# A change to a kernel

A Trainium2 kernel in raw Bass. Each change is traced through the code before it is run; then its result is given, and at the end why.

## The inputs

From the reference program:

~~~python
D_MODEL = 1024
BATCH = 1
SEQ = 512
DEPTH = 1
CHUNK = 64
Q_BLOCK = 128
ROPE_THETA = 10000.0
NORM_EPS = 1e-6
DA_HEADS = 8
DA_HEAD_DIM = 64
DA_V_DIM = 2 * DA_HEAD_DIM
DA_QK_WIDTH = DA_HEADS * 2 * DA_HEAD_DIM
DA_V_WIDTH = DA_HEADS * DA_V_DIM
ML_HEADS = 4
ML_INNER = 2 * D_MODEL
ML_HEAD_DIM = ML_INNER // ML_HEADS
ML_CONV = 4
ML_QKV_BLOCK = 4
MEM_LEN = 256
CA_HEADS = 4
CA_HEAD_DIM = D_MODEL // CA_HEADS
CA_WIDTH = CA_HEADS * CA_HEAD_DIM
N_BRANCH = 3
IN_SIZES = (DA_QK_WIDTH, DA_QK_WIDTH, DA_V_WIDTH, ML_INNER, ML_INNER, CA_WIDTH, N_BRANCH * D_MODEL)
IN_WIDTH = DA_QK_WIDTH * 2 + DA_V_WIDTH + ML_INNER * 2 + CA_WIDTH + N_BRANCH * D_MODEL
N_EXPERTS = 32
TOP_K = 4
D_FF = D_MODEL
SWIGLU_LIMIT = 7.0
SWIGLU_ALPHA = 1.702
kernel_name = 'hybrid_diffattn_mlstm_memxattn_moe_block'
~~~

The reference program's inputs, by name, type and shape:

~~~text
x: float32 [1, 512, 1024]
mem: float32 [1, 256, 1024]
attn_norm_g: float32 [1, 1024]
w_in: float32 [1, 1024, 11264]
b_gate: float32 [1, 3072]
da_q_norm_g: float32 [1, 64]
da_k_norm_g: float32 [1, 64]
da_lambda_q1: float32 [1, 64]
da_lambda_k1: float32 [1, 64]
da_lambda_q2: float32 [1, 64]
da_lambda_k2: float32 [1, 64]
da_subln_g: float32 [1, 128]
ml_conv_w: float32 [1, 4, 2048]
ml_conv_b: float32 [1, 2048]
ml_wq: float32 [1, 512, 4, 4]
ml_wk: float32 [1, 512, 4, 4]
ml_wv: float32 [1, 512, 4, 4]
ml_w_if: float32 [1, 6144, 8]
ml_b_if: float32 [1, 8]
ml_out_norm_g: float32 [1, 2048]
ml_skip: float32 [1, 2048]
mem_norm_g: float32 [1, 1024]
ca_w_kv: float32 [1, 1024, 2048]
ca_q_norm_g: float32 [1, 256]
ca_k_norm_g: float32 [1, 256]
w_branch_da: float32 [1, 1024, 1024]
w_branch_ml: float32 [1, 2048, 1024]
w_branch_ca: float32 [1, 1024, 1024]
w_out: float32 [1, 1024, 1024]
ffn_norm_g: float32 [1, 1024]
router_w: float32 [1, 1024, 32]
router_b: float32 [1, 32]
w_gate_up: float32 [1, 32, 1024, 2048]
b_gate_up: float32 [1, 32, 2048]
w_down: float32 [1, 32, 1024, 1024]
b_down: float32 [1, 32, 1024]
~~~

## The kernel

This version passes the check below. Parts that the changes do not touch are left out, as marked.

~~~python
import math
from contextlib import ExitStack
import numpy as np
import concourse.bass as bass
from concourse import mybir
F32 = mybir.dt.float32
I32 = mybir.dt.int32
R32 = mybir.dt.float32r
ALU = mybir.AluOpType
ACT = mybir.ActivationFunctionType
AX = mybir.AxisListType.X
ds = bass.ds
P = 128
D = 1024
S = 512
# ... lines 16 to 24 left out
NE, TOPK, FF = 32, 4, 1024
# ... lines 26 to 39 left out
COLS = {}
def _cols(layout):
    at = 0
    for name, n in layout:
        COLS[name] = (at, n)
        at += n
    return at
# ... lines 47 to 59 left out
class Core:
    def __init__(self, nc, ctx, A):
        self.nc, self.ctx, self.A = nc, ctx, A
# ... lines 63 to 68 left out
        self.chains = {e: nc.alloc_semaphore(f"{e}_steps") for e in ("dve", "act", "pool")}
# ... lines 70 to 73 left out
    def rounded(self, name, t, n=None, at=0):
        n = n or int(np.prod(t.shape[1:]))
        return self.nc.alloc_sbuf_tensor_at(name, [P, n], R32, offset=self.base[t.name] + 4 * at)
    def place(self, name, n, at, dt=F32, parts=P):
        t = self.nc.alloc_sbuf_tensor_at(name, [parts, n], dt, offset=at)
        self.base[t.name] = at
        return t
    def sem(self, name):
        self.sems.append(self.nc.alloc_semaphore(name))
# ... lines 83 to 87 left out
    def col(self, name, i=0, n=1):
        at = COLS[name][0]
        return self.cols[:, at + i:at + i + n]
# ... lines 91 to 101 left out
def refill(K, sp, q, i):
    sp.dma_start(K.wraw[:, i, :], K.A["w_units"][ds(q * 4 + i, 1)].rearrange("o p n -> (o p) n")).then_inc(K.s_unit[i], 16)
# ... lines 104 to 111 left out
    nc, A = K.nc, K.A
# ... lines 113 to 119 left out
    K.s_prep_lo, K.s_tab = s_lo, s_tab
# ... lines 121 to 150 left out
    K.mem_scaled, K.mem_turned = mem_scaled, mem_turned
    K.mem_hi = lambda act, k: keep_hi(act, KT + k)
    K.mem_lo = lambda dve, k: keep_lo(dve, KT + k)
# ... lines 154 to 234 left out
def stage_da(K, ctx):
    nc, A = K.nc, K.A
    sb = lambda n, s: K.sb("da_" + n, s, ctx=ctx)
    slab, s_w = K.da_slab, K.s_daw
# ... lines 239 to 273 left out
    def _(sp):
        for i in range(4):
            refill(K, sp, 0, i)
        with sp.Fori(1, NH // 2) as hp:
            for par in range(2):
                sp.wait_ge(s_proj, (hp * 2 + (par - 1)) * TT)
                sp.dma_start(slab[par][:], A["w_qkv"][ds(hp * 2 + par, 1)].rearrange("o p k n -> (o p) k n")
                             ).then_inc(s_w[par], 16)
# ... lines 282 to 414 left out
    def _(act):
# ... lines 416 to 433 left out
        def keep_y(h):
            act.wait_ge(s_yT, START + h + 1)
            y = K.y_daT[:, h * S:(h + 1) * S] if isinstance(h, int) else K.y_daT[:, ds(h * S, S)]
# ... lines 437 to 444 left out
        def slab_hi(n, par, i):
            if i == 0:
                act.wait_ge(s_w[par], 16 if isinstance(n, int) else (n - par) * 8 + 16)
# ... lines 448 to 613 left out
def stage_ca(K, ctx):
    nc, A = K.nc, K.A
# ... lines 616 to 637 left out
    K.s_ca_x, K.s_ca_y, K.s_ca_yk = s_xu, s_y, s_yk
# ... lines 639 to 848 left out
    def _(dve):
# ... lines 850 to 882 left out
        def keep_y(n):
            for j in range(4):
                dve.wait_ge(s_y, 4 * n + j + 1)
                nc.vector.tensor_copy(K.y_caT[:, ds((4 * n + j) * S, S)], yb[j % 2][:]).then_inc(s_yk, 1)
# ... lines 887 to 914 left out
def stage_ml(K, ctx):
    nc, A = K.nc, K.A
# ... lines 917 to 962 left out
    at = {what: n for n, what in enumerate(order)}
    def user(u):
        u -= QX * 4
        return at[("x", u)] if u < NX else at[("z", (u - NX) // CT, (u - NX) % CT)]
# ... lines 967 to 972 left out
    K.s_ml_pjk, K.n_ml_pj, K.s_ml_y, K.s_ml_u = s_pjk, len(order), s_y, s_u
# ... lines 974 to 988 left out
    def _(pe):
        def slot(what):
            n = at[what]
# ... lines 992 to 1045 left out
        def scores(h, j):
            if j == 0:
                pe.wait_ge(s_pjk, at[("kq", h, CT - 1)] + 1)
# ... lines 1049 to 1140 left out
    def _(act):
        def took(what):
            if at[what] < AHEAD:
                return xb[at[what]][:]
            act.wait_ge(s_pj, at[what] + 1 - AHEAD)
            return pj[at[what] % 2][:]
# ... lines 1147 to 1230 left out
    def _(pool):
# ... lines 1232 to 1247 left out
        for h in range(MLH):
# ... lines 1249 to 1258 left out
            for c in range(CT if h + 1 < MLH else 2):
                pool.wait_ge(s_u, h * CT + c + 1)
                pool.wait_ge(s_pjk, at[("z", h, c)] + 1)
# ... lines 1262 to 1265 left out
    def _(dve):
# ... lines 1267 to 1374 left out
        dve.wait_ge(s_pjk, at[("z", MLH - 1, CT - 1)] + 1)
# ... lines 1376 to 1381 left out
def stage_mix(K, ctx):
    nc, A = K.nc, K.A
# ... lines 1384 to 1396 left out
    YDA, YCA, YML, MIX = 0, 8, 16, 32
    place = {YDA: (K.y_daT[:], K.rounded("mix_da_lo", K.y_daT), yH[:, 0:KT * S]),
             YCA: (K.y_caT[:], K.rounded("mix_ca_lo", K.y_caT), yH[:, KT * S:]),
             YML: (K.xcT[:], K.rounded("mix_ml_lo", K.xcT), yH[:]),
             MIX: (mixT[:], K.rounded("mix_lo_mix", mixT), mixH[:])}
    def tile_hi(kind, k):
        src, _, hi = place[kind]
        at = ds(k * S, S)
        nc.scalar.activation(hi[:, at], src[:, at], ACT.Copy).then_inc(s_acast, 1)
    def tile_lo(dve, kind, k):
        src, lo, hi = place[kind]
        at = ds(k * S, S)
        dve.wait_ge(s_acast, kind + k + 1)
        nc.vector.tensor_tensor(lo[:, at], src[:, at], hi[:, at].bitcast(F32),
# ... lines 1411 to 1413 left out
    wxh, wxl, wx = yH[:, 0:KT * S], place[YCA][1], K.y_caT[:]
    hn = K.place("rt_hn", TT * D, K.base[yH.name] + 4 * KT * S)[:].rearrange("p (t d) -> p t d", t=TT)
    r0 = K.base[K.xcT.name]
    rt = lambda name, at, n, dt=F32, parts=P: K.place("rt_" + name, n, r0 + 4 * at, dt, parts)
    hnT = [rt(f"hnT{i}", i * D, D) for i in range(2)]
    G = [rt(f"spots{h}", at, 8 * P, R32)[:].rearrange("p (k t r) -> p k t r", k=TOPK, t=2) for h, at in enumerate((4096, 0))]
# ... lines 1420 to 1425 left out
    K.combT, K.bdn = rt("combT", 4096, S, R32, 3 * NE), rt("bdn_split", 5120, D, R32, 3 * NE)
# ... lines 1427 to 1430 left out
    top, at8, names = (rt(n, 7040 + i * 32, TT * 8, dt)[:].rearrange("p (t m) -> p t m", t=TT) for i, (n, dt) in enumerate(
# ... lines 1432 to 1435 left out
    row, rowl, ex = (rt(n, 7856 + i * 16, 16)[:].rearrange("p (k t) -> p k t", k=TOPK)
                     for i, n in enumerate(("row", "rowl", "ex")))
    ss, rs, den, tokf = (rt(n, 7904 + i * 8, m) for i, (n, m) in enumerate(
        (("ss", TT), ("rs", TT), ("den", TT), ("tokf", TT))))
    cnt, nbk, off, lim = (rt(n, 7952 + i * 8, m, parts=NE) for i, (n, m) in enumerate(
# ... lines 1441 to 1443 left out
    keys, above, seated = (rt(n, 8056 + i * NE, NE, parts=NE) for i, n in enumerate(("keys", "above", "seated")))
    key, rank, less = (rt(n, 8152 + 8 * i, 1, parts=NE) for i, n in enumerate(("key", "rank", "less")))
    (s_wx, s_xhi, s_xlo, s_c, s_ss, s_rs, s_hn, s_hd, s_tr, s_trk, s_lg, s_ind, s_pos, s_ex, s_exd, s_rw, s_oh, s_li,
     s_first, s_nb, s_off, s_cb, s_cbT, s_b1, s_bh, s_mhi, s_mlo, s_seat, s_seated, s_rg, s_tk, s_ls, s_dh, s_dl, s_ch) = (K.sem("rt_" + n) for n in (
         "out_units", "out_units_hi", "out_units_lo", "const", "sumsq", "rstd", "hn", "hn_stored", "hnT", "hnT_kept",
         "logits", "chosen", "places", "shifted", "exp", "told", "spots", "listed", "first", "blocks", "offsets",
         "shares", "sharesT", "bias_up", "bias_hi", "moe_hi", "moe_lo", "seat", "seated", "router_gain", "told_tokens",
# ... lines 1451 to 1456 left out
    wide4 = wide[:].rearrange("p (k t e) -> p k t e", k=TOPK, t=TT)
    share = K.rec[:].bitcast(F32).rearrange("p (t k f) -> p k t f", t=TT, k=TOPK)[:, :, :, 2]
    lb, pb = K.banks[0:3:2], K.banks[1:6:4]
    block = K.block
    @block.sync
    def _(sp):
        def pairs(q):
            for i in range(RING):
                sp.wait_ge(s_y if i % 2 else s_g, q * 2 + (i // 2 - 1))
                refill(K, sp, q + Q0, i)
        with sp.Fori(1, CA0 // RING + 1) as q:
            pairs(q)
        sp.wait_ge(s_y, KT)
        sp.dma_start(h1, A["x"].rearrange("(t p) d -> p t d", p=P)).then_inc(s_x, 16)
        with sp.Fori(CA0 // RING + 1, ML0 // RING + 1) as q:
            pairs(q)
        sp.wait_ge(s_y, 2 * KT)
        sp.dma_start(wx.rearrange("p (u n) -> p u n", u=4),
                     A["w_units"][4 * Q0 + OUT0 + 4:4 * Q0 + OUT0 + 8].rearrange("u p n -> p u n")).then_inc(s_wx, 16)
        with sp.Fori(0, 2) as it:
            for u in range(12):
                s = it * 4 + u // 3
                if u % 3 == 1:
                    sp.wait_ge(s_half, s + 1)
                else:
                    sp.wait_ge(s_y if u % 3 else s_g, s + (2 * KT + 1))
                refill(K, sp, *unit(it * 3 + (ML0 // RING + 1 + Q0), u))
        for dst, name in ((braw[0:NE, :], "b_gu"), (braw[NE:2 * NE, :], "b_gu"), (gf[:], "g_ffn"), (rw[:], "rw"),
                          (rbias[:], "rb"), (eb[:], "eb"), (tri[:], "tri"), (iota[:], "iota"),
                          (tokf[:], "tokf"), (lim[:], "lim"), (bdn[0:NE, :], "b_dn"), (bdn[NE:2 * NE, :], "b_dn"),
# ... lines 1487 to 1502 stand in the diff
            pe.wait_ge(K.s_wlo, q * 4 + (Q0 * 4 + i + 1))
            for k in range(KT):
                if ready is not None:
                    pe.wait_ge(s_asplit, ready + k + 1)
                w = slice(k * P, (k + 1) * P)
                x = slice((k0 + k) * S, (k0 + k + 1) * S)
                wl, xl = wlo[:, i, w], lo[:, x]
                nc.tensor.matmul(bank[:], whi[:, i, w], hi[:, x], start=(k0 + k == 0), stop=False)
                nc.tensor.matmul(bank[:], whi[:, i, w], xl, start=False, stop=False)
                mm = nc.tensor.matmul(bank[:], wl, hi[:, x], start=False, stop=(k0 + k == depth - 1))
            return mm
        def step(s, par, q, off, kind, depth, ready_y=None):
            pe.wait_ge(s_sg, START - 1 + s)
            mm = product(gb[par], *unit(q, off), xH, xL, 0, KT)
            mm.then_inc(s_g, 1)
            pe.wait_ge(s_m, START - 1 + s)
            _, lo, hi = place[kind]
            for n in range(depth // KT):
                r = None if ready_y is None or (depth > KT and n == 0) else ready_y + n * KT
                mm = product(yb[par], *unit(q, off + 1 + n), hi, lo, n * KT, depth, r)
                if n + 1 < depth // KT:
                    mm.then_inc(s_half, 1)
            mm.then_inc(s_y, 1)
        pe.wait_ge(K.s_ml_pjk, K.n_ml_pj)
        for i in range(2):
            step(i, i, 0, 2 * i, YDA, KT, YDA if i == 0 else None)
        with pe.Fori(1, KT // 2) as it:
            for i in range(2):
                step(it * 2 + i, i, it, 2 * i, YDA, KT)
        pe.wait_ge(s_asplit, YML)
# ... lines 1533 to 1540 left out
        def out(bank, t, j, wh, wl):
            for k in range(2):
                a = slice((2 * j + k) * S + t * P, (2 * j + k) * S + (t + 1) * P)
                w = slice(k * 512, (k + 1) * 512)
                ml = place[MIX][1][:, a]
# ... lines 1546 to 1639 left out
    def _(act):
        chain = Chain(act, K.chains["act"])
        def sigmoid(s, par, col):
            act.wait_ge(s_sg, START - 1 + s)
            chain(nc.scalar.activation(bg[par][:], K.col("b_gate", 0, 24)[:, ds(col, 1)], ACT.Copy))
# ... lines 1645 to 1661 left out
        act.wait_ge(s_y, 2 * KT)
        for k in range(KT, 2 * KT):
            tile_hi(YML, k)
        with act.Fori(0, 2) as it:
            for i in range(4):
                for n in range(3):
                    unit_hi(K, act, *unit(it * 3 + (ML0 // RING + Q0), 3 * i + 2 + n))
                sigmoid(it * 4 + (2 * KT + i), i % 2, it * 4 + (2 * KT + i))
                act.wait_ge(s_add, START + KT + it * 4 + (i + 1))
                tile_hi(MIX, it * 4 + i)
            chain.restart()
        for g in range(2, 4):
            unit_hi(K, act, *unit(OUT0 // RING + Q0, g))
        act.wait_ge(s_y, 3 * KT)
        act.wait_ge(s_wx, 16)
        for u in range(4):
            w = slice(u * 1024, (u + 1) * 1024)
            nc.scalar.activation(wxh[:, w], wx[:, w], ACT.Copy).then_inc(s_xhi, 1)
        act.wait_ge(s_b1, 1)
        nc.scalar.activation(K.moe_bias[0:64, :], braw[:], ACT.Copy).then_inc(s_bh, 1)
        nc.scalar.activation(bdt[NE:2 * NE, :], bdn[NE:2 * NE, :], ACT.Copy).then_inc(s_dh, 1)
        for i in (0, 2):
            nc.scalar.activation(K.bdn[i * NE:(i + 1) * NE, :], bdn[i * NE:(i + 1) * NE, :], ACT.Copy)
        def keep_hnT(t):
            act.wait_ge(s_tr, t + 1)
            if t == 1:
                act.wait_ge(s_dl, 1)
            if t >= 2:
                act.wait_ge(s_lg, t - 1)
            for i in range(2):
# ... lines 1692 to 1698 stand in the diff
            act.wait_ge(s_h, TT + t + 1)
            nc.scalar.activation(hn[:, t, :], h1[:, t, :], ACT.Square, accum_out=ss[:, t:t + 1]).then_inc(s_ss, 1)
            if 0 < t < 3:
                keep_hnT(t - 1)
            if t < 3:
                moe_hi(t)
            if t == 2:
                keep_hnT(2)
        keep_hnT(3)
        for h in range(2):
            act.wait_ge(s_ex, h + 1)
            nc.scalar.activation(ex[:, :, H[h]], ex[:, :, H[h]], ACT.Exp).then_inc(s_exd, 1)
            if h == 0:
                moe_hi(3)
        act.wait_ge(s_cbT, 1)
        nc.scalar.activation(K.combT[:], K.banks[4][0:3 * NE, :], ACT.Copy).then_inc(s_ch, 1)
    @block.gpsimd
    def _(pool):
        for used in (s_sg, s_m, s_add):
            pool.sem_inc(used, START)
        chain = Chain(pool, K.chains["pool"])
        pool.wait_ge(s_m, START + 3 * KT)
        pool.wait_ge(s_add, START + 2 * KT)
        chain(nc.gpsimd.memset(K.moe_bias[64:P, :].bitcast(F32), 0.0))
        chain(nc.gpsimd.memset(K.moe_Xg[:], 0.0))
        pool.wait_ge(s_c, CONSTS)
        rw3 = rw[:].rearrange("p (k e) -> p k e", k=KT)
        nc.gpsimd.tensor_tensor(rw3, rw3, K.col("g_ffn", 0, KT).unsqueeze(2).broadcast_to([P, KT, NE]), ALU.mult).then_inc(s_rg, 1)
        nc.gpsimd.tensor_copy(K.moe_sel[0][:], K.moe_pick[:, 0:1].broadcast_to([P, P]))
        for t in range(TT):
# ... lines 1729 to 1732 left out
        nc.gpsimd.indirect_dma_start(K.moe_Xg[:], None, K.hn_d, bass.IndirectOffsetOnAxis(ap=K.first[:, 0, 0:1], axis=0),
                                     bounds_check=S - 1, oob_is_err=False).then_inc(K.s_Xg, 16)
        pool.sem_inc(K.s_LG, 1)
# ... lines 1736 to 1743 left out
    def _(dve):
        chain = Chain(dve, K.chains["dve"])
        def combine(s, par, c, branch):
            dve.wait_ge(s_sg, START + 1 + s)
            dve.wait_ge(s_y, s + 1)
            cols = mixT[:, ds(c * S, S)]
# ... lines 1750 to 1787 left out
        def moe_lo(u):
            dve.wait_ge(s_mhi, u + 1)
            nc.vector.tensor_tensor(K.moe_lo[u][:], K.moe_raw[u][:], K.moe_hi[u][:].bitcast(F32),
# ... lines 1791 to 1846 left out
        for t in range(TT - 1):
            add(1, t)
            if t:
                moe_lo(t - 1)
# ... lines 1851 to 1872 left out
        chain(nc.vector.tensor_copy(cnt[:], K.banks[2][0:NE, 0:1]))
        chain(nc.vector.scalar_tensor_tensor(key[:], cnt[:], 64.0, tiec, ALU.mult, ALU.add))
        chain(nc.vector.tensor_scalar(above[:], keys[:], key[:], None, ALU.is_gt))
        chain(nc.vector.tensor_reduce(rank[:], above[:], AX, ALU.add))
        nc.vector.tensor_scalar(seated[:], seat, rank[:], None, ALU.is_equal).then_inc(s_seat, 1)
        chain(nc.vector.tensor_scalar(less[:], rank[:], NBIG - 0.5, float(P - NS), ALU.is_gt, ALU.mult))
        nc.vector.tensor_scalar(K.orec[:].rearrange("p (b f) -> p b f", f=2)[:, :, 1], orow, less[:], None, ALU.subtract)
        chain(nc.vector.tensor_tensor(cnt[:], cnt[:], less[:], ALU.add))
        chain(nc.vector.tensor_tensor(lim[:], cnt[:].broadcast_to([NE, 3]), lim[:], ALU.is_gt))
        nc.vector.tensor_reduce(nbk[:], lim[:], AX, ALU.add).then_inc(s_nb, 1)
        chain(nc.vector.tensor_tensor(wide4, oh, b_k(b_t(eb[:], TT), TT), ALU.mult))
        chain(nc.vector.tensor_reduce(rowl, wide4, AX, ALU.add))
        chain(nc.vector.tensor_tensor(rowl, rowl, row, ALU.add))
        nc.vector.tensor_copy(K.idx[:], rowl.rearrange("p k t -> p (k t)"))
        dve.wait_ge(s_off, 1)
        chain(nc.vector.tensor_copy(off[:], K.banks[5][0:NE, 0:1]))
        chain(nc.vector.tensor_scalar(lim[:], lim[:], -float(FAR), float(FAR), ALU.mult, ALU.add))
        for b in range(3):
            chain(nc.vector.tensor_scalar(lim[:, b:b + 1], lim[:, b:b + 1], off[:], float(b), ALU.add, ALU.add))
        nc.vector.tensor_copy(K.nover[:], K.banks[5][0:1, 8:9])
        dve.wait_ge(s_seated, 1)
        nc.vector.tensor_copy(K.order[:], K.banks[6][0:1, 0:NE])
        dve.wait_ge(s_ls, 1)
        nc.vector.tensor_copy(into(2).bitcast(F32), K.banks[7][:, 0:NE]).then_inc(s_first, 1)
        dve.wait_ge(s_ch, 1)
        nc.vector.tensor_tensor(K.combT[2 * NE:3 * NE, :], K.banks[4][2 * NE:3 * NE, :], K.combT[2 * NE:3 * NE, :].bitcast(F32),
                                ALU.subtract)
        nc.vector.tensor_copy(K.oidx[:], lim[:])
        chain.restart()
@staged
def stage_moe(K, ctx):
# ... lines 1904 to 1910 stand in the diff
    fold, onto = K.place("moe_fold", HF, b0 + 8 * FF + 8 * HF), K.place("moe_onto", NS, b0 + 8 * FF + 12 * HF)
    aTh, aTl = K.place("moe_aTh", FF, b1, R32), K.place("moe_aTl", FF, b1 + 4 * FF, R32)
    XTh = [K.place("moe_XTh0", KT * P, b1 + 8 * FF, R32), K.rounded("moe_XTh1", K.y_daT, KT * P, 0)]
    XTl = [K.place("moe_XTl0", KT * P, b1 + 12 * FF, R32), K.rounded("moe_XTl1", K.y_daT, KT * P, KT * P)]
    Xg, LG = K.moe_Xg, K.moe_LG
    sel = K.moe_sel
    h1 = K.h1.rearrange("p (t d) -> p t d", t=TT)
    LS, LO_list = (sb(n, [P, 4], I32) for n in ("LS", "LO"))
    Hb, Yb, Tb = K.banks[0:4], K.banks[4:6], K.banks[6:8]
    (s_hi, s_lo, s_use, s_LS, s_XT, s_XTh, s_XTl, s_sel, s_sg, s_cl, s_a, s_aT, s_aTh, s_aTl,
     s_ys, s_sc, s_LO, s_bd, s_h1, s_fk, s_fd, s_fc, s_yt, s_yw) = (K.sem("moe_" + n) for n in (
         "unit_hi", "unit_lo", "unit_used", "list_late", "XT", "XT_hi", "XT_lo", "bias_row",
         "silu", "up_clipped", "a", "aT", "aT_hi", "aT_lo", "y", "scattered", "over_list", "bias_down", "h1", "to_fold", "folded", "fold_const", "y_rest", "y_weighed"))
    CAPPED = ALPHA * LIMIT / (1.0 + math.exp(-ALPHA * LIMIT))
    DOWN = range(4, 8)
    B = 12 * NE + 4
    ORDER = (0, 1, 2, 3, 8, 9, 10, 11, 4, 5, 6, 7)
    LAST = (6, 7, 4, 5)
    def count(n, pos):
        if isinstance(n, int) and n == 0:
            return pos + 5 if pos < 4 else pos + 1
        if isinstance(n, int) and n == NE:
            return 12 * NE + LAST.index(pos) + 1
        return n * 12 + (pos + 1)
    def exists(n, pos):
        if isinstance(n, int) and n == 0:
            return pos not in DOWN
        if isinstance(n, int) and n == NE:
            return pos in DOWN
        return True
    def ring(n, pos):
        if isinstance(n, int) and n == 0 and pos >= 8:
            return (4, 5, 2, 3)[pos - 8]
        return pos % 6
# ... lines 1945 to 1956 stand in the diff
        elif isinstance(n, int) and n == 1 and pos in (2, 3):
            act.wait_ge(s_use, count(0, pos + 8))
        elif isinstance(n, int) and n == NE:
            act.wait_ge(s_use, count(n - 1, pos if pos >= 6 else pos + 6))
        else:
            act.wait_ge(s_use, count(n, pos - 6) if pos >= 6 else count(n - 1, pos + 6))
        nc.scalar.activation(HI[ring(n, pos)][:], RAW[pos][:], ACT.Copy).then_inc(s_hi, 1)
    def lo(dve, n, pos):
        if not exists(n, pos):
            return
        dve.wait_ge(s_hi, count(n, pos))
        nc.vector.tensor_tensor(LO[pos][:], RAW[pos][:], HI[ring(n, pos)][:].bitcast(F32),
                                ALU.subtract).then_inc(s_lo, 1)
    def unit(pe, done, pos, ring, bank, xh, xl, k0, start, stop, small=0):
        pe.wait_ge(s_lo, done)
        if small:
            for k in range(4):
                w = slice(k * HF, (k + 1) * HF)
                x = slice((k0 + k) * P, (k0 + k + 1) * P)
                nc.tensor.matmul(bank[:], xh[:, x], HI[ring][:, w], start=start and k == 0, stop=False)
                mm = nc.tensor.matmul(bank[:], xh[:, x], LO[pos][:, w], start=False, stop=stop and k == 3)
            mm.then_inc(s_use, 1)
            return
        for k in range(4):
            w = slice(k * HF, (k + 1) * HF)
            x = slice((k0 + k) * P, (k0 + k + 1) * P)
            nc.tensor.matmul(bank[:], xh[:, x], HI[ring][:, w], start=start and k == 0, stop=False)
            nc.tensor.matmul(bank[:], xh[:, x], LO[pos][:, w], start=False, stop=False)
            mm = nc.tensor.matmul(bank[:], xl[:, x], HI[ring][:, w], start=False, stop=stop and k == 3)
        mm.then_inc(s_use, 1)
    def turn_x(pe, n):
        pe.wait_ge(s_Xg, n * 16 + 16)
# ... lines 1989 to 1993 left out
    def up_half(pe, n, par, j, half, place, small=0):
# ... lines 1995 to 1999 left out
        if half == 0:
            nc.tensor.matmul(Hb[j][:], sel[par][:], K.moe_bias[:, j * HF:(j + 1) * HF], start=True, stop=False)
        done, pos, ring = place
# ... lines 2003 to 2014 left out
    def places(n, at):
        return [(count(n, at + i), at + i, ring(n, at + i)) for i in range(2)]
# ... lines 2017 to 2027 left out
    def first_half(pe):
        done, pos, ring = count(0, 0), 0, 0
        x, w = [slice(k * P, (k + 1) * P) for k in range(4)], [slice(k * HF, (k + 1) * HF) for k in range(4)]
        pe.wait_ge(s_sel, 1)
        nc.tensor.matmul(Hb[0][:], sel[0][:], K.moe_bias[:, 0:HF], start=True, stop=False)
        pe.wait_ge(s_lo, done)
        pe.wait_ge(s_XTh, 1)
        for k in range(4):
            nc.tensor.matmul(Hb[0][:], XTh[0][:, x[k]], HI[ring][:, w[k]], start=False, stop=False)
        for k in range(4):
            nc.tensor.matmul(Hb[0][:], XTh[0][:, x[k]], LO[pos][:, w[k]], start=False, stop=False)
        pe.wait_ge(s_XTl, 1)
        for k in range(4):
            mm = nc.tensor.matmul(Hb[0][:], XTl[0][:, x[k]], HI[ring][:, w[k]], start=False, stop=False)
# ... lines 2042 to 2087 left out
    def swiglu(dve, n, half, ready, small=0):
# ... lines 2089 to 2098 left out
        nc.vector.scalar_tensor_tensor(a[0:rows, half * HF:(half + 1) * HF], sg[0:rows, :], CAPPED, um[0:rows, :], ALU.min,
                                       ALU.mult).then_inc(s_a, 1)
    def keep_a_hi(act, n, half, free, small=0):
# ... lines 2102 to 2105 left out
        nc.scalar.activation(cut(aTh[:, half * HF:(half + 1) * HF]), cut(Tb[half][:]), ACT.Copy,
                             scale=1.0 / ALPHA).then_inc(s_aTh, 1)
    def keep_a_lo(dve, n, half, small=0):
        dve.wait_ge(s_aTh, n * 2 + (half + 1))
        cols = slice(half * HF, (half + 1) * HF)
# ... lines 2111 to 2137 left out
    def fetch(pool, n, entries, small=0):
# ... lines 2139 to 2141 left out
        entry(pool, LG, s_LG, n, entries)
        nc.gpsimd.indirect_dma_start(Xg[0:rows, :], None, K.hn_d,
                                     bass.IndirectOffsetOnAxis(ap=LG[0:rows, 0:1], axis=0),
                                     bounds_check=S - 1, oob_is_err=False).then_inc(s_Xg, 16)
    def bias_row(pool, n, par, e, free, small=0):
        if free is not None:
            hold(K, pool, s_use, free)
        if small:
            nc.gpsimd.memset(sel[par][:, NS:P].bitcast(F32), 0.0)
            nc.gpsimd.tensor_copy(sel[par][:, 0:NS], K.moe_pick[:, ds(e, 1)].broadcast_to([P, NS])).then_inc(s_sel, 1)
            return
        nc.gpsimd.tensor_copy(sel[par][:], K.moe_pick[:, ds(e, 1)].broadcast_to([P, P])).then_inc(s_sel, 1)
    def late(pool, n, entries, small=0, w=None):
        rows = NS if small else P
        if not (isinstance(n, int) and n == 0):
            hold(K, pool, s_sc, n * 16)
        entry(pool, LS, s_LS, n, entries)
        hold(K, pool, s_ys, n * 2 + 2)
        if small:
            nc.gpsimd.tensor_scalar(y[0:NS, 0:512], y[0:NS, 0:512], LS[0:NS, 2:3].bitcast(F32), None, ALU.mult).then_inc(s_yw, 1)
            hold(K, pool, s_yw, w)
        nc.gpsimd.indirect_dma_start(A["out"], bass.IndirectOffsetOnAxis(ap=LS[0:rows, 0:1], axis=0), y[0:rows, :], None,
                                     bounds_check=S - 1, oob_is_err=False, compute_op=ALU.add).then_inc(s_sc, 16)
    def overflow(eng, body, ready=None):
        count_ = eng.value_load(K.nover[0:1, 0:1], min_val=0, max_val=OVER)
        with eng.If(count_ > 0):
            if ready is not None:
                ready()
            with eng.Fori(0, OVER) as i:
                body(i, NE + i)
    def pair(it, turn, last=0):
        turn(it * 2 + 1, 1, True, 1, 0, 0, it * 5)
        turn(it * 2 + 2, 0, True, 0, 1, 1 - last, None, it * 5, it)
    with nc.Block(no_gpsimd_drain=True) as block:
        @block.sync
# ... lines 2177 to 2183 stand in the diff
                    load(sp, here if pos in DOWN else ahead, pos)
                    if first and pos == 3:
                        sp.wait_ge(s_h1, 2 * TT)
                        sp.dma_start(A["out"].rearrange("(t p) d -> p t d", p=P), h1).then_inc(K.s_acc, 16)
            refill(0, True)
# ... lines 2189 to 2201 stand in the diff
        @block.tensor
        def _(pe):
            def turn(n, par, more, cur=0, prev=0, nxt=0, f=None, g=None, it=None):
                def ups(j, half):
                    at = (0, 2, 8, 10)[j] + half
                    up_half(pe, n, par, j, half, (count(n, at), at, at % 6), cur)
                def downs(p):
                    half = p % 2
                    unit(pe, count(n, p), p, p % 6, Yb[p // 6], aTh, aTl, 4 * half, half == 0, half == 1, prev)
                ups(0, 0)
                if prev:
                    fold_down(pe, g + 3, Hb[3])
                ups(0, 1)
                if not prev:
                    turn_a(pe, n - 1, 1)
                ups(1, 0)
                if prev:
                    turn_a(pe, n - 1, 1)
                if cur:
                    fold_down(pe, f, Hb[0])
                ups(1, 1)
                pe.wait_ge(s_aTl, START + n * 2 - 1)
                pe.wait_ge(s_XTl, n + 1)
                downs(4)
                if cur:
                    fold_down(pe, f + 1, Hb[1])
                pe.wait_ge(s_aTl, START + n * 2)
                downs(5)
                downs(6)
                downs(7)
                turn_a(pe, n, 0)
# ... lines 2233 to 2267 left out
            def item(i, n):
                spot = [(i * 12 + (B + q + 1), p, q % 6) for q, p in enumerate(ORDER)]
# ... lines 2270 to 2277 left out
        def _(act):
# ... lines 2279 to 2316 left out
                    elif slot == 10:
                        silu(act, n, 1, count(n, 9))
                    if slot == 10 and more:
                        keep_x_hi(act, n + 1, 1 - par, nxt)
                    if slot == 11 and cur:
                        silu(act, n, 1, f + 4, 1)
                    ahead(n, slot)
            hi(act, 0, 8)
            keep_x_hi(act, 0, 0)
            hi(act, 0, 9)
            silu(act, 0, 0, count(0, 1))
            hi(act, 0, 10)
            hi(act, 0, 11)
            act.wait_ge(K.s_acc, 16)
            keep_x_hi(act, 1, 1, SMALL[0])
            keep_a_hi(act, 0, 0, None)
            for pos in range(2):
                hi(act, 1, pos)
            silu(act, 0, 1, count(0, 9))
            for pos in range(2, 5):
                hi(act, 1, pos)
            with act.Fori(0, PAIRS - 1) as it:
                pair(it, turn)
            pair(PAIRS - 1, turn, 1)
            turn(NE - 1, 1, False)
            hi(act, NE, 4)
            hi(act, NE, 5)
            keep_a_hi(act, NE - 1, 1, NE * 12 - 4)
            weigh(act, NE - 1, 1, 12 * NE + 3)
            weigh(act, NE - 1, 0, 12 * NE + 4)
            def item(i, n):
# ... lines 2348 to 2354 stand in the diff
                for half in range(2):
                    for q in range(4):
                        item_hi(4 * half + q)
                    silu(act, n, half, base + (4 * half + 2))
                for half in range(2):
                    keep_a_hi(act, n, half, base)
                for q in range(8, 12):
                    item_hi(q)
                for j in range(2):
                    weigh(act, n, j, base + (10 + 2 * j))
            overflow(act, item)
        @block.gpsimd
        def _(pool):
            pool.sem_inc(s_hi, 8)
            pool.sem_inc(s_lo, 6)
            pool.sem_inc(s_use, 4)
            pool.sem_inc(s_aT, START)
            pool.sem_inc(s_aTl, START)
            listed = lambda e: K.first[:, ds(e, 1), :]
            pool.sem_inc(s_sel, 1)
            pool.sem_inc(s_fd, 1)
            nc.gpsimd.tensor_tensor(onto[:], K.ident[:, 0:NS], K.ident[:, NS:P], ALU.add).then_inc(s_fc, 1)
            def turn(n, par, more, cur=0, prev=0, nxt=0, f=None, g=None, it=None):
                if more:
                    e = expert(pool, n + 1)
                    fetch(pool, n + 1, listed(e), nxt)
                    bias_row(pool, n + 1, 1 - par, e, n * 12, nxt)
                late(pool, n - 1, listed(expert(pool, n - 1)), prev, it + 1 if prev else None)
            def list_over():
                pool.wait_ge(K.s_fill, 32)
                for t in range(TT):
# ... lines 2386 to 2407 left out
            def item(i, n):
                e = pool.value_load(K.over_sb[0:1, ds(i * 2, 1)], min_val=0, max_val=NE - 1)
                row = pool.value_load(K.over_sb[0:1, ds(i * 2 + 1, 1)], min_val=0, max_val=NE * CAP)
                pool.dma_start(LO_list[:], K.lists[ds(row, P), :]).then_inc(s_LO, 16)
# ... lines 2412 to 2418 left out
        def _(dve):
# ... lines 2420 to 2466 left out
            def item(i, n):
                base = i * 12 + B
                def item_lo(q):
                    pos = ORDER[q]
                    dve.wait_ge(s_hi, base + (q + 1))
                    nc.vector.tensor_tensor(LO[pos][:], RAW[pos][:], HI[q % 6][:].bitcast(F32),
# ... lines 2473 to 2483 left out
def program(nc, A):
    with ExitStack() as ctx:
        K = Core(nc, ctx, A)
        K.half = K.sb("half", [P, 16])
        K.ones = K.sb("ones", [P, P])
        K.lamv = K.sb("lamv", [P, 8])
        K.over_sb, K.nover = K.sb("over_sb", [1, OVER * 2], I32), K.sb("nover", [1, 1], I32)
        K.first = K.sb("first", [P, NE, 4], I32)
        K.s_lam = K.sem("lambda")
        K.held = nc.alloc_semaphore("pool_waits")
        K.lists = nc.dram_tensor("lists", [LROWS, 4], I32, kind="Internal").ap()
        K.over = nc.dram_tensor("over", [OVER, 2], I32, kind="Internal").ap()
        K.hn_d = nc.dram_tensor("hn_d", [S, D], F32, kind="Internal").ap()
        K.y_daT = K.sb("y_daT", [P, NH * S])
        K.h1 = K.y_daT[:]
        K.order = K.sb("order", [1, NE], I32)
        K.rec, K.orec = K.sb("rec", [P, 16 * 4], I32), K.sb("orec", [NE, 3 * 2], I32)
        K.idx, K.oidx, K.moe_LG = K.sb("idx", [P, 16], I32), K.sb("oidx", [NE, 3], I32), K.sb("moe_LG", [P, 4], I32)
        K.yda_d = nc.dram_tensor("yda_d", [P, NH * S], F32, kind="Internal").ap()
        with ExitStack() as c0:
# ... lines 2504 to 2507 left out
            K.wlo = K.rounded("unit_lo", wraw)[:].rearrange("p (u n) -> p u n", u=4)
            K.s_unit = [nc.alloc_semaphore(f"unit{i}") for i in range(4)]
            K.mlcols, K.s_mlcols = K.place("mlcols", MLH * 28, K.base[K.first.name]), nc.alloc_semaphore("ml_cols")
            K.s_whi, K.s_wlo, K.s_yda = (nc.alloc_semaphore(n) for n in ("unit_hi", "unit_lo", "y_da_back"))
            with ExitStack() as c1:
                K.memH, K.memL = (K.sb(n, [P, KT, M], R32, ctx=c1) for n in ("memH", "memL"))
                with ExitStack() as c2:
                    K.da_slab = [K.sb(f"da_slab{i}", [P, KT, 384], ctx=c2) for i in range(2)]
                    K.da_shi = [K.sb(f"da_slab_hi{i}", [P, KT, 384], R32, ctx=c2) for i in range(2)]
                    K.s_daw = [nc.alloc_semaphore(f"da_slab{i}") for i in range(2)]
                    K.rope = K.sb("rope", [P, TT, 64], ctx=c2)
                    K.dag = K.sb("dag", [P, 2, 64], ctx=c2)
                    K.lam = K.sb("lam", [P, 4, DH], ctx=c2)
                    K.ropeC = K.sb("ropeC", [P, TT, 2, 64], ctx=c2)
                    K.ropeS = K.sb("ropeS", [P, TT, 2, 64], ctx=c2)
                    K.da_slo = [K.rounded(f"da_slab_lo{i}", K.da_slab[i]) for i in range(2)]
                    K.s_slab_hi, K.s_slab_lo = K.sem("da_slab_hi"), K.sem("da_slab_lo")
                    K.early = c2
                    with nc.Block(no_gpsimd_drain=True) as K.block:
                        stage_prep(K)
                        stage_da(K)
                K.forget_sems()
                shared = ExitStack()
                K.block = shared.enter_context(nc.Block(no_gpsimd_drain=True))
                stage_ca(K)
            K.xcT = K.sb("xcT", [P, 16 * S], ctx=c0)
            stage_ml(K)
            K.yH, K.mixH = K.sb("yH", [P, 16 * S], R32, ctx=c0), K.sb("mixH", [P, KT * S], R32, ctx=c0)
            K.mixT, K.sg = K.sb("mixT", [P, KT * S], ctx=c0), [K.sb(f"mix_sg{i}", [P, S], ctx=c0) for i in range(2)]
            K.mix_tmp, _ = K.sb("mix_tmp", [P, S], ctx=c0), K.sb("behind_tmp", [P, 2 * FF - S], ctx=c0)
            K.moe_bias, K.moe_pick = K.place("moe_bias", 2 * FF, K.base[K.mix_tmp.name], R32), K.sb("moe_pick", [P, NE], ctx=c0)
            K.moe_sel = [K.sb(f"moe_sel{i}", [P, P], R32, ctx=c0) for i in range(2)]
# ... lines 2540 to 2551 stand in the diff
            shared.close()
            K.forget_sems()
            stage_moe(K)
def layouts(x, mem, attn_norm_g, w_in, b_gate, da_q_norm_g, da_k_norm_g, da_lambda_q1, da_lambda_k1,
            da_lambda_q2, da_lambda_k2, da_subln_g, ml_conv_w, ml_conv_b, ml_wq, ml_wk, ml_wv, ml_w_if,
            ml_b_if, ml_out_norm_g, ml_skip, mem_norm_g, ca_w_kv, ca_q_norm_g, ca_k_norm_g, w_branch_da,
            w_branch_ml, w_branch_ca, w_out, ffn_norm_g, router_w, router_b, w_gate_up, b_gate_up, w_down,
            b_down):
    def col(a):
        return np.asarray(a).reshape(-1, P).T
    def slabs(w, n):
        w = np.asarray(w)
        return np.ascontiguousarray(w.reshape(w.shape[0] // P, P, -1, n).transpose(2, 1, 0, 3))
    w = np.asarray(w_in)[0]
    q, k, v, mx, mz, cq, gt = np.split(w, np.cumsum([D, D, D, MLI, MLI, D]), axis=1)
    out = {"x": np.asarray(x)[0], "mem": np.asarray(mem)[0]}
    out["cols"] = np.concatenate([
        col(attn_norm_g[0]), col(mem_norm_g[0]), col(da_subln_g[0]), col(ca_q_norm_g[0]), col(ca_k_norm_g[0]),
        col(b_gate[0]).reshape(P, 3, KT)[:, [0, 2, 1]].reshape(P, 24), col(ffn_norm_g[0])], axis=1)
    out["ident"] = np.eye(P, dtype=np.float32)
    half = DH // 2
    inv = np.float32(10000.0) ** (-(np.arange(half, dtype=np.float32) * np.float32(2.0 / DH)))
    ang = np.arange(S, dtype=np.float32)[:, None] * inv[None, :]
    rope = np.concatenate([np.cos(ang), np.sin(ang)], axis=1).astype(np.float32)
    out["rope"] = rope.reshape(TT, P, 64).transpose(1, 0, 2)
    rep = lambda a: np.broadcast_to(np.asarray(a), (P,) + np.asarray(a).shape)
    out["dag"] = np.stack([rep(da_q_norm_g[0]), rep(da_k_norm_g[0])], axis=1)
    out["lam"] = np.stack([rep(a[0]) for a in (da_lambda_q1, da_lambda_q2, da_lambda_k1, da_lambda_k2)], axis=1)
    qs, ks, vs = slabs(q, P), slabs(k, P), slabs(v, P)
    out["w_qkv"] = np.concatenate([qs, ks, vs], axis=3)
    kv = np.asarray(ca_w_kv)[0]
    pieces = lambda w: slabs(w, 512).reshape(2, P, 4, 2 * 512).transpose(0, 2, 1, 3)
    units = [np.stack([pieces(kv[:, :D]), pieces(cq), pieces(kv[:, D:])], axis=1).reshape(-1, P, KT * P),
             slabs(mx, P).reshape(-1, P, KT * P), slabs(mz, P).reshape(-1, P, KT * P)]
    wb = np.stack([np.asarray(a)[0].reshape(16, 32, 4, 4) for a in (ml_wq, ml_wk, ml_wv)])
    out["w_blocks"] = wb.reshape(3, 16, P, 4).transpose(2, 0, 1, 3)
# ... lines 2588 to 2590 left out
    full = full.reshape(3, 16, P, P)
    out["blocks_qk"] = full[0:2].transpose(3, 0, 1, 2)
    out["blocks_v"] = full[2].transpose(1, 0, 2)
    wi = np.asarray(ml_w_if)[0].reshape(3, 16, 32, 4, 8)
    wi = np.broadcast_to(wi[:, :, :, None], (3, 16, 32, 4, 4, 8)).reshape(3, 16, P, 4, 8)
# ... lines 2596 to 2602 left out
    out["mlcols"] = mc.reshape(P, 7, 4, 4).transpose(0, 2, 1, 3).reshape(P, MLH * 28)
    gs = slabs(gt, P).reshape(3, KT, P, KT, P)
    for g, w in ((0, w_branch_da), (2, w_branch_ca), (1, w_branch_ml)):
        b = slabs(w[0], P)
        b = b.reshape(KT, P, -1, KT, P).transpose(0, 2, 1, 3, 4)
        units.append(np.concatenate([gs[g][:, None], b], axis=1).reshape(-1, P, KT * P))
    units.append(slabs(w_out[0], 512).reshape(2, P, 4, 2, 512).transpose(0, 2, 1, 3, 4).reshape(8, P, KT * P))
    out["w_units"] = np.concatenate(units)
    out["g_ffn"], out["rb"] = rep(ffn_norm_g[0]), rep(router_b[0])
    out["rw"] = np.asarray(router_w)[0].reshape(KT, P, NE).transpose(1, 0, 2).reshape(P, KT * NE)
    out["eb"] = rep((np.arange(NE) * CAP).astype(np.float32))
    out["tri"] = np.triu(np.ones((P, P), np.float32), 1)
    tok = np.arange(S, dtype=np.int32).reshape(TT, P).T
    rec = np.zeros((P, TT, TOPK, 4), np.int32)
    rec[..., 0] = tok[:, :, None]
    rec[..., 1] = tok[:, :, None]
    out["rec"] = rec.reshape(P, TT * TOPK * 4)
    out["tokf"] = tok.astype(np.float32)
    out["iota"] = rep(np.arange(P, dtype=np.float32))
    orec = np.zeros((NE, 3, 2), np.int32)
    orec[..., 0] = np.arange(NE)[:, None]
    orec[..., 1] = np.arange(NE)[:, None] * CAP + P * np.arange(1, 4)
    out["orec"] = orec.reshape(NE, 6)
    out["ove"] = np.tile(np.array([[0, NE * CAP]], np.int32), (OVER, 1))
    seats = np.empty(NE, np.float32)
    seats[[i for i in range(NE) if not KINDS_OF[i]] + [i for i in range(NE) if KINDS_OF[i]]] = np.arange(NE)
    ties = NE - 1 - np.arange(NE) + (1 << 20) * (np.arange(NE) == 0)
    sort = np.zeros((NE, 2 * NE + 5), np.float32)
    sort[:, 0:NE], sort[:, NE:2 * NE], sort[:, 64], sort[:, 65] = ties, seats, ties, np.arange(NE)
    sort[:, 66:69] = np.arange(NE)[:, None] * CAP + P * np.arange(1, 4)
    out["sort"] = sort
    out["lim"] = np.tile(np.array([[P, 2 * P, 3 * P]], np.float32), (NE, 1))
    HF = FF // 2
    gu = np.asarray(w_gate_up)[0].reshape(NE, 2, 4, P, 2, 2, HF)
    dn = np.asarray(w_down)[0].reshape(NE, 2, 4, P, 2, HF)
    units = [gu[..., 0, 0, :], gu[..., 1, 0, :], dn[..., 0, :], dn[..., 1, :], gu[..., 0, 1, :], gu[..., 1, 1, :]]
# ... lines 2639 to 2645 stand in the diff
    pick[np.arange(2 * NE), np.arange(2 * NE) % NE] = 1.0
    out["pick"] = pick
    fill = np.zeros((LROWS, 4), np.int32)
    fill[:, 0] = FAR
    out["fill"] = fill.reshape(P, LROWS // P * 4)
    return {k: np.ascontiguousarray(a) for k, a in out.items()}
def kernel(**inputs):
    import concourse.bacc as bacc
    from concourse.bass_utils import run_bass_kernel_spmd
    nc = bacc.Bacc("TRN2", target_bir_lowering=False, num_devices=1)
    arrays = {"in_" + n: a for n, a in layouts(**inputs).items()}
    A = {n[3:]: nc.dram_tensor(n, a.shape, mybir.dt.from_np(a.dtype), kind="ExternalInput").ap()
         for n, a in arrays.items()}
    A["out"] = nc.dram_tensor("out", (S, D), F32, kind="ExternalOutput").ap()
    program(nc, A)
    r = run_bass_kernel_spmd(nc, [arrays], core_ids=[0])
    return r.results[0]["out"].reshape(1, S, D)
~~~

## The check

Each version is built for the chip and then run in the instruction-level simulator with its race detector on. The run must end, and the outputs must be finite and agree with the reference within bounds. A version can fail by a data race, a semaphore race, a deadlock, NaN or inf, wrong values, a read of memory that it has not written, or a refusal by the build. The simulator fills memory that was never written with NaN and refuses most reads of bytes that still belong to an earlier tile.

## Change 1, to the kernel above

~~~diff
--- before.py
+++ after.py
@@ -1487,16 +1487,16 @@
                           (bdn[2 * NE:3 * NE, :], "b_dn"), (K.rec[:], "rec"),
                           (K.orec[:], "orec"), (K.moe_pick[:], "pick"), (sort[:], "sort")):
             sp.dma_start(dst, A[name]).then_inc(s_c, 16)
-        for u in range(4):
-            sp.dma_start(K.moe_raw[u][:], A["w_moe"][u]).then_inc(K.s_moew[u], 16)
+        for u in range(2):
+            sp.dma_start(K.moe_two[u][:], A["w_moe"][u]).then_inc(K.s_moew[u], 16)
         sp.dma_start(K.lists.rearrange("(p r) f -> p (r f)", p=P), A["fill"]).then_inc(K.s_fill, 16)
         sp.dma_start(K.over, A["ove"]).then_inc(K.s_fill, 16)
         for t in range(TT):
             sp.wait_ge(s_hn, t + 1)
             sp.dma_start(K.hn_d[t * P:(t + 1) * P, :], hn[:, t, :]).then_inc(s_hd, 16)
-        for u in (8, 9, 10, 11, 4, 5, 6, 7):
+        for u in (4, 5, 2, 3):
             sp.wait_ge(s_o, 2 * TT)
-            sp.dma_start(K.moe_raw[u][:], A["w_moe"][u]).then_inc(K.s_moew[u], 16)
+            sp.dma_start(K.moe_two[u][:], A["w_moe"][u]).then_inc(K.s_moew[u], 16)
     @block.tensor
     def _(pe):
         def product(bank, q, i, hi, lo, k0, depth, ready=None):
@@ -1692,7 +1692,7 @@
                 op = nc.scalar.activation(hnT[t % 2][:, i * 512:(i + 1) * 512], K.banks[4 + t % 2 * 2 + i][:], ACT.Copy)
             op.then_inc(s_trk, 1)
         def moe_hi(u):
-            act.wait_ge(K.s_moew[u], 16)
+            act.wait_ge(K.s_moew[u // 2], 16)
             act.wait_ge(s_o, TT)
             nc.scalar.activation(K.moe_hi[u][:], K.moe_raw[u][:], ACT.Copy).then_inc(s_mhi, 1)
         for t in range(TT):
@@ -1904,7 +1904,7 @@
     nc, A = K.nc, K.A
     sb = lambda n, s, dt=F32: K.sb("moe_" + n, s, dt, ctx=ctx)
     HF, U = FF // 2, 4 * (FF // 2)
-    RAW, LO, HI, s_w, s_LG, s_Xg = K.moe_raw, K.moe_lo, K.moe_hi, K.s_moew, K.s_LG, K.s_Xg
+    RAW, TWO, LO, HI, s_w, s_LG, s_Xg = K.moe_raw, K.moe_two, K.moe_lo, K.moe_hi, K.s_moew, K.s_LG, K.s_Xg
     b0, b1 = K.base[K.xcT.name] + 4 * 2 * U, K.base[K.yH.name] + 4 * KT * S
     a, y = K.place("moe_a", FF, b0), K.place("moe_y", D, b0 + 4 * FF)
     um, sg = K.place("moe_um", HF, b0 + 8 * FF), K.place("moe_sg", HF, b0 + 8 * FF + 4 * HF)
@@ -1945,12 +1945,12 @@
     def expert(eng, n):
         return eng.value_load(K.order[0:1, ds(n, 1)], min_val=0, max_val=NE - 1)
     def load(sp, e, pos):
-        sp.dma_start(RAW[pos][:], A["w_moe"][ds(e * 12 + pos, 1)].rearrange("o p n -> (o p) n")
-                     ).then_inc(s_w[pos], 16)
+        sp.dma_start(TWO[pos // 2][:], A["w_moe"][ds(e * 6 + pos // 2, 1)].rearrange("o p n -> (o p) n")
+                     ).then_inc(s_w[pos // 2], 16)
     def hi(act, n, pos):
         if not exists(n, pos):
             return
-        act.wait_ge(s_w[pos], n * 16 if pos in DOWN else n * 16 + 16)
+        act.wait_ge(s_w[pos // 2], n * 16 if pos in DOWN else n * 16 + 16)
         if isinstance(n, int) and n == 0:
             if pos in (10, 11):
                 act.wait_ge(s_use, count(0, pos - 8))
@@ -2177,7 +2177,7 @@
         def _(sp):
             def refill(n, first=False):
                 here, ahead = None if first else expert(sp, n), expert(sp, n + 1)
-                for pos in range(12):
+                for pos in range(1, 12, 2):
                     if first and pos in DOWN:
                         continue
                     sp.wait_ge(s_use, count(n, pos))
@@ -2189,13 +2189,13 @@
             with sp.Fori(1, NE - 1) as n:
                 refill(n)
             here = expert(sp, NE - 1)
-            for pos in DOWN:
+            for pos in DOWN[1::2]:
                 sp.wait_ge(s_use, count(NE - 1, pos))
                 load(sp, here, pos)
             def item(i, n):
                 e = sp.value_load(K.over_sb[0:1, ds(i * 2, 1)], min_val=0, max_val=NE - 1)
                 sp.wait_ge(s_use, i * 12 + B)
-                for pos in ORDER:
+                for pos in ORDER[0::2]:
                     load(sp, e, pos)
             overflow(sp, item, lambda: sp.wait_ge(K.s_ov, 20 * 16))
             sp.wait_ge(s_sc, 16 * NE)
@@ -2348,7 +2348,7 @@
                 base = i * 12 + B
                 def item_hi(q):
                     pos = ORDER[q]
-                    act.wait_ge(s_w[pos], n * 16 + 16)
+                    act.wait_ge(s_w[pos // 2], n * 16 + 16)
                     act.wait_ge(s_use, base + (q - 5 if q >= 6 else 0))
                     nc.scalar.activation(HI[q % 6][:], RAW[pos][:], ACT.Copy).then_inc(s_hi, 1)
                 keep_x_hi(act, n, 0)
@@ -2540,12 +2540,13 @@
             U = 4 * (FF // 2)
             homes = [K.base[K.xnH.name] + 4 * U * j for j in range(4)] + [K.base[K.mixH.name] + 4 * U * j for j in range(4)] + \
                     [K.base[K.y_caT.name] + 4 * U * j for j in range(2)] + [K.base[K.yH.name] + 4 * U * j for j in range(2)]
-            K.moe_raw = [K.place(f"moe_raw{j}", U, at) for j, at in enumerate(homes)]
-            K.moe_lo = [K.rounded(f"moe_lo{j}", K.moe_raw[j]) for j in range(12)]
+            K.moe_two = [K.place(f"moe_two{j}", 2 * U, at) for j, at in enumerate(homes[0::2])]
+            K.moe_raw = [K.moe_two[j // 2][:, j % 2 * U:(j % 2 + 1) * U] for j in range(12)]
+            K.moe_lo = [K.rounded(f"moe_lo{j}", K.moe_two[j // 2], U, j % 2 * U) for j in range(12)]
             homes = [K.base[wraw.name] + 4 * U * j for j in range(4)] + [K.base[K.xcT.name] + 4 * U * j for j in range(2)]
             K.moe_hi = [K.place(f"moe_hi{j}", U, at, R32) for j, at in enumerate(homes)]
             K.moe_Xg = K.place("moe_Xg", D, K.base[K.sg[0].name])
-            K.s_moew = [nc.alloc_semaphore(f"moe_unit{j}") for j in range(12)]
+            K.s_moew = [nc.alloc_semaphore(f"moe_two{j}") for j in range(6)]
             K.s_acc, K.s_fill, K.s_ov, K.s_LG, K.s_Xg = (nc.alloc_semaphore(n) for n in (
                 "moe_acc", "lists_empty", "over_listed", "moe_list", "moe_gathered"))
             stage_mix(K)
@@ -2639,7 +2640,7 @@
     moe = np.empty((NE, 6, 2, P, 4, HF), np.float32)
     for i, w in enumerate(units):
         moe[:, i] = w.transpose(0, 1, 3, 2, 4)
-    out["w_moe"] = moe.reshape(NE * 12, P, 4 * HF)
+    out["w_moe"] = moe.reshape(NE * 6, 2, P, 4 * HF).transpose(0, 2, 1, 3).reshape(NE * 6, P, 8 * HF)
     out["b_gu"] = np.asarray(b_gate_up)[0].reshape(NE, 2, 2, HF).transpose(0, 2, 1, 3).reshape(NE, 2 * FF)
     out["b_dn"] = np.asarray(b_down)[0]
     pick = np.zeros((P, NE), np.float32)
~~~

### Trace

1. The hunks in order.
- Mix, sync queue: four loads of `K.moe_raw[0..3]` become two loads of `K.moe_two[0..1]` on `K.s_moew[0..1]`.
- Mix, sync queue: the late loads `(8, 9, 10, 11, 4, 5, 6, 7)` become pairs `(4, 5, 2, 3)`.
- `moe_hi(u)` waits on `K.s_moew[u // 2]`.
- `stage_moe` names `TWO`.
- `load` writes `TWO[pos // 2]` from row `e * 6 + pos // 2`; `hi` waits on `s_w[pos // 2]`.
- `refill` runs odd positions only; the tail runs `DOWN[1::2]`; the overflow item runs `ORDER[0::2]`.
- `item_hi` waits on `s_w[pos // 2]`.
- Allocation: six tensors `moe_two{j}` of `2 * U`; `moe_raw` become views; `moe_lo` placed by offset; six semaphores.
- Host: `w_moe` becomes `[NE * 6, P, 8 * HF]`.

2. Addresses. U = 2048 elements = 8192 bytes. `homes[0::2]` gives xnH+0, xnH+16384, mixH+0, mixH+16384, y_caT+0, yH+0. Each `moe_two` spans 16384 bytes, the two old homes exactly. `K.rounded(name, moe_two[j // 2], U, j % 2 * U)` gives base + 4·(j%2)·2048, the old address of unit j; `place` records `self.base[t.name]`, so the lookup finds its key. `RAW[pos][:]` re-slices a [128, 2048] fp32 access pattern, the same operand shape for the scalar and vector engines. `hn` at yH + 16384 begins where `moe_two5` ends. No space grows.

3. Host layout. `moe` is (NE, 6, 2, P, 4, HF). The old row was e·12 + 2i + half. The new reshape (NE·6, 2, P, 2048), transposed to (NE·6, P, 2, 2048), puts half h in columns h·2048 onward of row e·6 + i. Unit pos is row e·6 + pos//2, columns (pos%2)·U, which is `moe_raw[pos]`. The mix loads `A["w_moe"][u]` read rows 0 to 5, expert 0, as rows 0 to 11 did. The largest row is 31·6 + 5 = 191, inside 192. Values match.

4. Mix loads. Pairs 0, 1 cover units 0 to 3 at the same place in the queue, same bytes. Pairs 4, 5, 2, 3 follow `sp.wait_ge(s_o, 2 * TT)` as each unit did. `moe_hi(0..3)` wait on pairs 0, 0, 1, 1 at 16, each with one DMA only, so 16 means all landed, as the Trainium skill states in "DMA: Bandwidth & Descriptors". `RAW` bytes are first written under the name `moe_two`, and the views read that name.

5. Does a pair load overwrite the even unit while it is still read? The buffer is `RAW`, aliased by `LO`, read by `hi`, rewritten by `lo`, read by the matmuls that end in `mm.then_inc(s_use, 1)`. The refill waits `sp.wait_ge(s_use, count(n, pos))` at odd pos only.
- n = 0: pos 1, 3, 9, 11 wait 6, 8, 10, 12; the even units count 5, 7, 9, 11. `s_use` starts at 4 from the pool.
- n = 1: waits 14, 16, 18, 20, 22, 24; PE order in the printed `turn` is 0, 1, 2, 3, then `downs` 4 to 7, so use k matches count 12 + k + 1. The lines for 8 to 11 are left out.
- n = 30: 362 to 372, same shape.
The odd wait value is one above the even one, so it covers every wait the old even load had. The Trainium skill, "TensorE: Matmul & The Clock Gate", states matmuls start and end in program order, so the count reaches the odd value after the even unit's matmuls end. Those waited `s_lo`, which waited `s_hi`. The overwrite is ordered.

6. Semaphore values on `s_w`. Pair 0: 16 from mix, refill(n) adds 16 for expert n+1; `hi(n, 0)` and `hi(n, 1)` wait n·16 + 16. After refill(30) the value is 512; `hi(31, ·)` waits 512. Pair 2: 16 from mix, skipped in refill(0); `hi(1, 4)` waits 16, refill(1) gives 32 for `hi(2, 4)`; refill(30) gives 496, the tail gives 512 for `hi(NE, 4)`. Can a wait be met by the next load? The next load of a pair waits the use of the odd unit, which follows `hi` of both units in the scalar queue through `s_hi` and `s_lo`. Both waits are passed before the next increment can start, and one DMA is in flight per semaphore.

7. Does the later issue of a load close a cycle? The load of pair p for turn n+1 now needs use count(n, 2p+1). Its first consumer is `hi(n+1, 2p)`, which already waits on `s_use`: in the general branch `count(n - 1, pos + 6)` for pos < 6, `count(n, pos - 6)` otherwise.
- `hi(1, 0)`: needs load after count(0, 1) = 6; `silu(act, 0, 0, count(0, 1))` stands before it in the scalar queue.
- `hi(1, 2)`: load needs 8; own wait is count(0, 10) = 11.
- `hi(2, 4)`: load needs count(1, 5) = 18; own wait is count(1, 10) = 23.
- `hi(2, 6)`: load needs 20; own wait is count(2, 0) = 25.
- `hi(2, 8)`, `hi(2, 10)`: loads need 22, 24; own waits 27, 29.
- `hi(1, 8)`: load needs 10; own wait count(1, 2) = 15.
In each case the consumer's existing wait is above the load's wait, and the sync queue's waits rise monotonically, so no earlier entry holds it longer. No new edge points backward.

8. The `first` refill. `if first and pos == 3` still fires, since 3 lies in `range(1, 12, 2)`: `sp.wait_ge(s_h1, 2 * TT)` and the store on `K.s_acc` keep their place after the pos-3 load. Positions 5 and 7 are skipped by `pos in DOWN`. `here if pos in DOWN else ahead` gives one expert to both halves, as pairs 2 and 3 lie wholly inside `DOWN`.

9. The tail. `DOWN[1::2]` is 5, 7; waits count(31, 5) = 378 and count(31, 7) = 380, above 377 and 379. `LAST` starts with 6: `hi(NE, 6)` waits count(31, 6) = 379 itself, but its load now needs 380, one more. Does use 380, `downs(7)` of turn 31, depend on `hi(NE, 6)`? It waits `s_lo` ≥ 380, met by `lo(31, 7)` after `hi(31, 7)`, whose increment is number 380, while `hi(NE, 6)` is number 385 and so later in the queue. The lines of `ahead` are left out. The printed order `ups(1, 1)`, `s_aTl` waits, `downs(4)` to `downs(7)` has no wait between `downs(6)` and `downs(7)` besides `s_lo`, so once 379 is reachable 380 is too. No cycle.

10. Overflow. `ORDER[0::2]` is 0, 2, 8, 10, 4, 6: pairs 0, 1, 4, 5, 2, 3, each once, after `sp.wait_ge(s_use, i * 12 + B)`, B = 388, all earlier uses. All six semaphores stand at 512; item 0 raises them to 528 and `item_hi` waits 32·16 + 16 = 528; item 1 waits 544 after use 400. Counts agree.

11. DMA shape: [128, 4096] fp32 on both sides, 16 KiB contiguous per partition, no cast, 128 partitions; a plain copy from the sync queue.

12. Weighing. Addresses, layout and semaphore values reproduce the old ones; no fault was found. The riskiest new access is the pair load over the even unit's `LO`, closed by `sp.wait_ge(s_use, count(n, pos))` at the odd position; next is the tail wait of `hi(NE, 6)` on use 380, which step 9 shows free of a cycle. The version should pass.

Verdict before the run: it passes the check (chance of passing: 85 in 100).

### Result

The version passed the check. It also gave the right result on a Trainium2 chip.

## Why change 1 passed

A near version read memory that it had not written, or went out of bounds:

~~~text
RuntimeError: Attempt to read data for sbuf tensor moe_raw0_5658 (id: 124) accessed memory that's potentially conflicting with
  - moe_two0_5670 (line 78, 
~~~

From that version to this one:

~~~diff
--- before.py
+++ after.py
@@ -2541,7 +2541,7 @@
             homes = [K.base[K.xnH.name] + 4 * U * j for j in range(4)] + [K.base[K.mixH.name] + 4 * U * j for j in range(4)] + \
                     [K.base[K.y_caT.name] + 4 * U * j for j in range(2)] + [K.base[K.yH.name] + 4 * U * j for j in range(2)]
-            K.moe_raw = [K.place(f"moe_raw{j}", U, at) for j, at in enumerate(homes)]
             K.moe_two = [K.place(f"moe_two{j}", 2 * U, at) for j, at in enumerate(homes[0::2])]
-            K.moe_lo = [K.rounded(f"moe_lo{j}", K.moe_raw[j]) for j in range(12)]
+            K.moe_raw = [K.moe_two[j // 2][:, j % 2 * U:(j % 2 + 1) * U] for j in range(12)]
+            K.moe_lo = [K.rounded(f"moe_lo{j}", K.moe_two[j // 2], U, j % 2 * U) for j in range(12)]
             homes = [K.base[wraw.name] + 4 * U * j for j in range(4)] + [K.base[K.xcT.name] + 4 * U * j for j in range(2)]
             K.moe_hi = [K.place(f"moe_hi{j}", U, at, R32) for j, at in enumerate(homes)]
~~~

The weakest place is the name under which the weight bytes are written. After the change every load writes `moe_two{j}`: `sp.dma_start(K.moe_two[u][:], A["w_moe"][u])` and `TWO[pos // 2][:]`. The readers still say `K.moe_raw[u][:]` and `RAW[pos][:]`.

The rule comes from the check and the message: the simulator refuses most reads through one tensor of bytes that belong to another tensor placed over them. The near version kept `K.moe_raw = [K.place(f"moe_raw{j}", U, at) ...]` as twelve separate tensors, which nothing wrote any more. The message shows this: a read of `moe_raw0_5658` conflicting with `moe_two0_5670`. The reader is likely `moe_hi(0)`; the message does not name it. The addresses there were the same, so that refusal is likely bookkeeping only; no chip run of that version is shown.

The line that keeps it right is `K.moe_raw = [K.moe_two[j // 2][:, j % 2 * U:(j % 2 + 1) * U] for j in range(12)]`: writer and reader are one tensor. `moe_lo` had to follow, since `rounded` looks up `self.base[t.name]` and needs the offset `j % 2 * U`. In the earlier kernel the loads wrote `moe_raw` itself.

The reload of a pair is ordered by `sp.wait_ge(s_use, count(n, pos))` at odd `pos`, one count above the even unit's.

The trace in hindsight. Step 4 decided it: bytes "first written under the name `moe_two`, and the views read that name". Steps 2 and 5 support it, though step 12 ranked other risks first.

Step 9's figure holds: "`hi(NE, 6)` waits count(31, 6) = 379"; `count(NE - 1, 6)` is 31·12 + 7 = 379, so that recount agrees, as do 378, 380, 385, 388, 512, 528 and 544. 

Steps 5, 7 and 9 rested on left-out lines: the order of units 8 to 11 in `turn`, and `ahead`. The run ending settles the cycle doubt on `hi(NE, 6)` for these inputs; whether the overflow path ran is not shown.

To carry over. When a change merges buffers so that a DMA writes a new tensor placed over old addresses, check that every reader goes through a view of that tensor, and that aliases placed by base lookup get the right offset. Check also that the merged reload waits for the later of the uses it overwrites.
